# A change to a kernel

A Trainium2 kernel in Tile. Each change is traced through the code before it is run; then its result is given, and at the end why.

## The inputs

From the reference program:

~~~python
D_MODEL = 1024
BATCH = 1
SEQ = 1024
DEPTH = 1
MIX_WIDTH = D_MODEL
HEAD_DIM = 64
N_HEADS = (MIX_WIDTH // 2) // HEAD_DIM
N_KV_HEADS = 2
ATTN_WIDTH = N_HEADS * HEAD_DIM
KV_WIDTH = N_KV_HEADS * HEAD_DIM
CONV_CH = MIX_WIDTH - ATTN_WIDTH
CONV_GROUPS = CONV_CH // HEAD_DIM
CONV_W = 31
IN_WIDTH = ATTN_WIDTH + 2 * KV_WIDTH + 2 * CONV_CH
Q_BLOCK = 128
GRID_W = 64
ROPE_THETA = 10000.0
ROPE_AXIS_DIM = HEAD_DIM // 2
N_KEYS = 128
N_EXPERTS = N_KEYS * N_KEYS
PEER_HEADS = 8
PEER_DQ = 256
PEER_TOPK = 16
TOKEN_CHUNK = 128
EPS = 1e-6
kernel_name = "hybrid_conv_gqa_peer_encoder"
_drawn_inputs = setup_inputs
def setup_inputs(seed: int = 0) -> dict:
    key = jax.random.key(seed)
    ks = jax.random.split(key, 16)
    f32 = jnp.float32
    nrm = lambda k, shp, sc: jax.random.normal(k, shp, f32) * sc
    return {
        "x": nrm(ks[0], (BATCH, SEQ, D_MODEL), 1.0),
        "norm1_g": 1.0 + nrm(ks[1], (D_MODEL,), 0.02),
        "w_in": nrm(ks[2], (D_MODEL, IN_WIDTH), D_MODEL ** -0.5),
        "q_norm_g": 1.0 + nrm(ks[3], (HEAD_DIM,), 0.02),
        "k_norm_g": 1.0 + nrm(ks[4], (HEAD_DIM,), 0.02),
        "conv_dw": nrm(ks[5], (CONV_W, 1, CONV_CH), CONV_W ** -0.5),
        "conv_b": nrm(ks[6], (CONV_CH,), 0.01),
        "conv_ln_g": 1.0 + nrm(ks[7], (CONV_CH,), 0.02),
        "conv_ln_b": nrm(ks[8], (CONV_CH,), 0.01),
        "w_out": nrm(ks[9], (MIX_WIDTH, D_MODEL), MIX_WIDTH ** -0.5),
        "norm2_g": 1.0 + nrm(ks[10], (D_MODEL,), 0.02),
        "peer_wq": nrm(ks[11], (D_MODEL, PEER_HEADS * PEER_DQ), D_MODEL ** -0.5),
        "peer_keys": nrm(ks[12], (2, N_KEYS, PEER_DQ // 2), (PEER_DQ // 2) ** -0.5),
        "peer_u": nrm(ks[13], (N_EXPERTS, D_MODEL), D_MODEL ** -0.5),
        "peer_v": nrm(ks[14], (N_EXPERTS, D_MODEL), 0.3),
        "final_g": 1.0 + nrm(ks[15], (D_MODEL,), 0.02),
    }
def setup_inputs(seed=0):
    import zlib
    import numpy as np
    out = dict(_drawn_inputs(seed))
    spreads = {}
    factors = {'norm1_g': 3.265,
     'q_norm_g': 8.0,
     'k_norm_g': 8.0,
     'conv_b': 14.269,
     'conv_ln_g': 11.79,
     'conv_ln_b': 23.676,
     'norm2_g': 9.994,
     'final_g': 8.215}
    for name, (base, spread) in spreads.items():
        noise = np.random.default_rng([zlib.crc32(name.encode()), seed]).standard_normal(out[name].shape)
        drawn = base * np.exp(spread * noise) if base else spread * noise
        out[name] = __import__('jax').numpy.asarray(drawn.astype(out[name].dtype))
    for name, factor in factors.items():
        out[name] = (out[name] * factor).astype(out[name].dtype)
    return out
~~~

## The kernel

This version passes the check below. Parts that the changes do not touch are left out, as marked.

~~~python
from contextlib import ExitStack
import numpy as np
import concourse.bass as bass
import concourse.tile as tile
from concourse import mybir
import concourse._compat as _compat
def _warn_once_fixed(msg, *args, **kwargs):
    kwargs.pop("level", None)
_compat.warn_once_per_call_stack = _warn_once_fixed
_compat.log.warn_once_per_call_stack = _warn_once_fixed
try:
    import concourse.bass as _b
    _b.log.warn_once_per_call_stack = _warn_once_fixed
except Exception:
    pass
F32 = mybir.dt.float32
F32R = mybir.dt.float32r
BF = mybir.dt.bfloat16
I32 = mybir.dt.int32
U32 = mybir.dt.uint32
AF = mybir.ActivationFunctionType
ALU = mybir.AluOpType
AX = mybir.AxisListType
PSUM = bass.MemoryType.PSUM
RIGHT = "right"
DRAM = bass.MemoryType.DRAM
P = 128
D = 1024
T = 1024
NT = T // P
DC = D // P
NH = 8
HD = 64
CW = 31
PAD = (CW - 1) // 2
NCT = 4
PH = 8
NK = 128
KK = 16
EPS = 1e-6
NEG = -3.4028234663852886e38
NB = [KK // (a + 1) for a in range(KK)]
NCAND = sum(NB)
NG = 3
TB = 32
GCH = 4
NPERS = 4
K0 = 28
WIN = 2
MAN = True
NROW = 5
PGAT = 64
RB = 4
NACT = 0
def peer_block(tc, I, out, dbg=None):
    nc = tc.nc
    ctx = ExitStack()
    V, A, G, PE, SY = nc.vector, nc.scalar, nc.gpsimd, nc.tensor, nc.sync
    def f(ap):
        return ap.bitcast(F32)
    def bc(ap, n, axis):
        s = list(ap.shape)
        return ap.unsqueeze(axis).to_broadcast(s[:axis] + [n] + s[axis:])
    def row(name):
        a = I[name]
        return bass.AP(tensor=a.tensor, offset=a.offset, ap=[[0, P], [1, a.shape[-1]]])
    def chain(*gens):
        for g_ in gens:
            yield from g_
    const = ctx.enter_context(tc.tile_pool(name="const", bufs=1))
    small = ctx.enter_context(tc.tile_pool(name="small", bufs=4))
    dram = ctx.enter_context(tc.tile_pool(name="dram", bufs=1, space=DRAM))
    ident = const.tile([P, P], F32, name="ident")
    SY.dma_start(ident[:], I["ident"])
    ones = const.tile([P, P], F32, name="ones")
    V.memset(ones[:], 1.0)
    mhalf = const.tile([P, 16], F32, name="mhalf")
    V.memset(mhalf[:], -0.5)
    def rpow(dst, src, n, scale):
        m = small.tile([P, 16], F32, name="rp")
        G.tensor_scalar(m[:, :n], src, scale, EPS, op0=ALU.mult, op1=ALU.add)
        G.tensor_tensor(dst, m[:, :n], mhalf[:, :n], op=ALU.pow)
    def rms_scale(src, junk):
        ss = small.tile([P, 1], F32, name="ss")
        A.activation(junk, src, AF.Square, accum_out=ss[:])
        rs = small.tile([P, 1], F32, name="rs")
        rpow(rs[:], ss[:], 1, 1.0 / D)
        return rs
    def split(hi, lo, src, hi_eng=A, lo_eng=V):
        if hi_eng is A:
            A.copy(hi, src)
        else:
            hi_eng.tensor_copy(hi, src)
        lo_eng.tensor_tensor(lo, src, f(hi), op=ALU.subtract)
    def mm3(ps, ah, al, bh, bl, start, stop):
        PE.matmul(ps, ah, bh, start=start, stop=False)
        PE.matmul(ps, ah, bl, start=False, stop=False)
        PE.matmul(ps, al, bh, start=False, stop=stop)
    with ExitStack() as fr:
        qk = fr.enter_context(tc.tile_pool(name="qk", bufs=1))
        Q = qk.tile([P, NT, NH * HD], F32, name="Q")
        KP = qk.tile([P, 2, T], F32R, name="KP")
        VV = qk.tile([P, NT, 2 * HD], F32, name="VV")
        cw = qk.tile([P, NCT, CW], F32, name="cw")
        cvec = qk.tile([P, 3, NCT], F32, name="cvec")
        y = [qk.tile([P, T], F32, name=f"y{c}") for c in range(NCT)]
        cv = fr.enter_context(tc.tile_pool(name="cv", bufs=4))
        cm_ = fr.enter_context(tc.tile_pool(name="cm", bufs=1))
        hp = [None] * NCT
        def conv_tile(c):
# ... lines 111 to 117 left out
            else:
                A.activation(y[c][:], hp[c][:, 0:T], AF.Identity, bias=cvec[:, 0, c:c + 1], scale=cw[:, c, 0:1])
                for w in range(1, CW):
                    for o in (0, 512):
                        m = cm_.tile([P, 512], F32, name="cm", tag="cm", bufs=2)
# ... lines 123 to 126 left out
        class Side:
            def __init__(self, gen):
                self.gen, self.done = gen, False
            def adv(self, n):
                for _ in range(n):
                    if not self.done and next(self.gen, "end") == "end":
                        self.done = True
        with ExitStack() as st:
            a_ = st.enter_context(tc.tile_pool(name="A", bufs=1))
            ps = st.enter_context(tc.tile_pool(name="psA", bufs=2, space=PSUM))
            g1 = a_.tile([P, D], F32, name="g1")
            gq = a_.tile([P, 4, HD], F32, name="gq")
            HT = [[a_.tile([P, 2, 512], F32R, name=f"HT{p}_{i}", tag="hT", bufs=16) for i in range(8)] for p in range(2)]
            def hT(p, dc, t0, n):
                th, o = divmod(t0, 512)
                return HT[p][th * 4 + dc // 2][:, dc % 2, o:o + n]
            def prep(t):
                h = a_.tile([P, D], F32, name="h", tag="h", bufs=2)
# ... lines 145 to 147 left out
                jk = a_.tile([P, D], BF, name="jk", tag="jk", bufs=1)
                rs = rms_scale(h[:], jk[:])
                V.scalar_tensor_tensor(h[:], h[:], rs[:], g1[:], op0=ALU.mult, op1=ALU.mult)
                for q4 in range(2):
                    pt = ps.tile([P, 4, P], F32, name="ptA", tag="t")
# ... lines 153 to 160 left out
            PQ = {}
            def qkv(t):
                pq = ps.tile([P, 768], F32, name="pq", tag="big")
                for dc in range(DC):
                    for st3 in range(3):
                        for (n0, n1) in ((0, 512), (512, 768)):
                            PE.matmul(pq[:, n0:n1], hT((0, 0, 1)[st3], dc, t * P, P),
                                      WQ[(0, 1, 0)[st3]][dc // 2][:, dc % 2, n0:n1],
                                      start=dc == 0 and st3 == 0, stop=dc == DC - 1 and st3 == 2)
                PQ[t] = pq
            KR = {}
            def rope_(t):
                pq = PQ.pop(t)
                rope = a_.tile([P, 4, HD], F32, name="rope", tag="rope", bufs=2)
# ... lines 175 to 178 left out
                sq = a_.tile([P, 640], F32, name="sq", tag="nq", bufs=2)
                A.activation(sq[:], pq[:, :640], AF.Square)
                ss = small.tile([P, 10], F32, name="ss10")
                V.tensor_reduce(ss[:], sq[:].rearrange("p (h d) -> p h d", d=HD), axis=AX.X, op=ALU.add)
                rs10 = small.tile([P, 10], F32, name="rs10")
                rpow(rs10[:], ss[:], 10, 1.0 / HD)
                n = a_.tile([P, 10, HD], F32, name="nq", tag="nq", bufs=2)
                V.tensor_tensor(n[:], pq[:, :640].rearrange("p (h d) -> p h d", d=HD), bc(rs10[:], HD, 2), op=ALU.mult)
                A.copy(VV[:, t, :], pq[:, 640:768])
                t2 = a_.tile([P, 10, HD], F32, name="t2", tag="nq", bufs=2)
                kr = a_.tile([P, 2, HD], F32, name="kr", tag="kr", bufs=2)
# ... lines 190 to 199 left out
            def ktrans(t):
                kr = KR.pop(t)
                pk = ps.tile([P, 4, P], F32, name="pk", tag="t")
                kd = a_.tile([P, 2, 2, HD], F32, name="kd", tag="kd", bufs=1)
                V.tensor_copy(kd[:], bc(kr[:], 2, 2))
                for kv in range(2):
                    PE.transpose(pk[:, kv, :], kd[:, kv].rearrange("p a b -> p (a b)"), ident[:])
                dst = KP[:, :, t * P:(t + 1) * P]
                A.copy(dst, pk[:, 0:2, :])
                V.tensor_tensor(dst[HD:], pk[HD:, 0:2, :], f(dst[HD:]), op=ALU.subtract)
# ... lines 210 to 218 left out
            WAG = {}
            def load_ag(c):
                w = []
                for blk in (c, NCT + c):
                    hl = [a_.tile([P, DC, P], F32R, name="wag", tag="wqkv", bufs=8) for _ in range(2)]
                    for d0 in range(0, DC, 4):
                        raw = a_.tile([P, 4, P], F32, name="wr2", tag="wraw", bufs=1)
                        SY.dma_start(raw[:], I["w_ag"][blk, :, d0:d0 + 4, :])
                        split(hl[0][:, d0:d0 + 4, :], hl[1][:, d0:d0 + 4, :], raw[:])
                    w.append(hl)
                WAG[c] = w
            def aggate(c):
                w = WAG.pop(c)
                hpc = cv.tile([P, T + 2 * PAD], F32, name=f"hp{c}", tag="hp")
# ... lines 233 to 235 left out
                for th in range(2):
                    pa = ps.tile([P, 2, 512], F32, name="pa", tag="big")
# ... lines 238 to 241 left out
                    sg = a_.tile([P, 512], F32, name="sg", tag="jk", bufs=1)
# ... lines 243 to 267 left out
            WQ = [[a_.tile([P, 2, 768], F32R, name=f"wq{p}{j}", tag="wqkv", bufs=8) for j in range(4)] for p in range(2)]
            for j in range(DC):
                raw = a_.tile([P, 768], F32, name="wraw", tag="wraw", bufs=1)
# ... lines 271 to 288 left out
        xp = ctx.enter_context(tc.tile_pool(name="xp", bufs=1, side=RIGHT))
        X = xp.tile([P, NT, D], F32, name="X")
        for t in range(NT):
            SY.dma_start(X[:, t, :], I["x"][t * P:(t + 1) * P, :])
        with ExitStack() as st:
            b_ = st.enter_context(tc.tile_pool(name="B", bufs=1))
            ps = st.enter_context(tc.tile_pool(name="psB", bufs=1, space=PSUM))
            def layernorm_units():
                avg = b_.tile([P, P], F32, name="avg")
                V.memset(avg[:], 1.0 / 512)
                vv = small.tile([P, NT], F32, name="vv")
                for th in range(2):
                    s_ = slice(th * 512, th * 512 + 512)
                    pm = ps.tile([P, 512], F32, name="pm", tag="pt", bufs=3)
# ... lines 303 to 308 left out
                    for c in range(NCT):
                        q_ = b_.tile([P, 512], F32, name="csq", tag="csq", bufs=4)
                        A.activation(q_[:], y[c][:, s_], AF.Square)
                        sqs.append(q_)
                    pv = ps.tile([P, 512], F32, name="pv", tag="pt", bufs=3)
# ... lines 314 to 319 left out
                rv = small.tile([P, NT], F32, name="rv")
                rpow(rv[:], vv[:], NT, 1.0 / 512)
                for th in range(2):
                    s_ = slice(th * 512, th * 512 + 512)
                    pr = ps.tile([P, 512], F32, name="pr", tag="pt", bufs=3)
                    for t4 in range(4):
                        dg = b_.tile([P, P], F32, name="dg", tag="dg", bufs=2)
# ... lines 327 to 332 left out
            WO = {}
            def load_wo(c, pool, tag, bufs):
                raw = b_.tile([P, D], F32, name="woraw", tag="woraw", bufs=2)
                SY.dma_start(raw[:], I["w_out"][c])
                hl = [pool.tile([P, D], F32R, name=f"wo{c}{p}", tag=tag, bufs=bufs) for p in range(2)]
                split(hl[0][:], hl[1][:], raw[:], lo_eng=G)
                WO[c] = hl
            def outproj(t, src):
                mT = [b_.tile([P, 4, P], F32R, name=f"mT{p}", tag=f"mT{p}", bufs=2) for p in range(2)]
# ... lines 342 to 345 left out
                else:
                    c0 = 0
                    pt = ps.tile([P, 4, P], F32, name="pmT", tag="pt", bufs=3)
# ... lines 349 to 351 left out
                for n0 in (0, 512):
                    po = ps.tile([P, 512], F32, name="pwo", tag="pt", bufs=3)
# ... lines 354 to 358 left out
            def conv_side():
                for s_ in sides:
                    yield from s_.gen
                yield from layernorm_units()
                for c in (6, 7):
                    load_wo(c, cv, "hp", 4)
                    yield
                for t in range(NT):
                    yield from outproj(t, None)
# ... lines 368 to 373 left out
            def stage1(t, h):
                kv = h // (NH // 2)
                if h % 4 == 0:
                    ptq = ps.tile([P, 4, P], F32, name="ptq", tag="pt", bufs=3)
                    qh = b_.tile([P, 4, P], F32R, name="qh", tag="qh", bufs=2)
                    ql = b_.tile([P, 4, P], F32R, name="ql", tag="ql", bufs=2)
                    qd = b_.tile([P, 4, 2, HD], F32, name="qd", tag="qd", bufs=2)
# ... lines 381 to 385 left out
                if h == 0:
                    sums_[t] = small.tile([P, NH], F32, name="sums")
                qh, ql = qT[t, kv]
                S = ps.tile([P, T], F32, name="S", tag="S", bufs=2)
# ... lines 390 to 392 left out
                mx = small.tile([P, 1], F32, name="mx")
                V.tensor_reduce(mx[:], S[:], axis=AX.X, op=ALU.max, negate=True)
                Pm = b_.tile([P, T], F32, name="Pm", tag="Pm", bufs=2)
                A.activation(Pm[:], S[:], AF.Exp, bias=mx[:], accum_out=sums_[t][:, h:h + 1])
                Pm_[t, h] = Pm
            def stage2(t, h):
                kv = h // (NH // 2)
                Pm = Pm_.pop((t, h))
                if h == 0:
                    po_[t] = ps.tile([P, NH * HD], F32, name="po", tag="po", bufs=1)
                po = po_[t]
                PT = b_.tile([P, NT, P], F32, name="PT", tag="PT", bufs=2)
                for q4 in range(2):
                    pt = ps.tile([P, 4, P], F32, name="ptP", tag="pt", bufs=3)
# ... lines 407 to 415 left out
                if h == NH - 1:
                    rz = small.tile([P, NH], F32, name="rz")
                    V.reciprocal(rz[:], sums_[t][:])
                    mo = b_.tile([P, NH, HD], F32, name="mo", tag="mo", bufs=2)
# ... lines 420 to 424 left out
            for i in range(len(units)):
# ... lines 426 to 431 left out
                cside.adv(1)
            cside.adv(1000)
            for g_ in pend:
                for _ in g_:
                    pass
            if dbg is not None and "y" in dbg:
                for c in range(NCT):
                    SY.dma_start(dbg["y"][c], y[c][:])
    if dbg is not None and "x2" in dbg:
        SY.dma_start(dbg["x2"].rearrange("(t p) d -> p t d", p=P), X[:])
    if dbg is not None and dbg.get("stop") == "front":
        for t in range(NT):
            SY.dma_start(out[t * P:(t + 1) * P, :], X[:, t, :])
        ctx.close()
        return
    ND = NT - NG
    TD = ND * P
    SD = dram.tile([NT, P, 2 * PH, NK], F32, name="SD")
    GD = dram.tile([max(TD // TB, 1), P, NK, TB], F32, name="GD")
    HDm = dram.tile([K0, P, TD], F32, name="HDm")
    gp = ctx.enter_context(tc.tile_pool(name="gp", bufs=1))
    h_ = ExitStack()
    hp_ = h_.enter_context(tc.tile_pool(name="hnp", bufs=1))
    HN = [hp_.tile([P, DC, TD], F32R, name=f"HN{p}") for p in range(2)]
    u_ = ExitStack()
    tk = u_.enter_context(tc.tile_pool(name="tk", bufs=1))
    hng, ge, gg = [], [], []
    iota = tk.tile([P, NK], F32, name="iota")
    SY.dma_start(iota[:], I["iota"])
    w_ = ExitStack()
    wp = w_.enter_context(tc.tile_pool(name="wp", bufs=1))
    psw = w_.enter_context(tc.tile_pool(name="psW", bufs=1, space=PSUM))
    HG = [wp.tile([P, DC, NG * P], F32R, name=f"HG{p}") for p in range(2)] if NG else None
    g2 = wp.tile([P, D], F32, name="g2")
    SY.dma_start(g2[:], row("norm2_g"))
    keys = wp.tile([P, 2, NK], F32, name="keys")
    SY.dma_start(keys[:], I["keysT"])
    def hnorm(t):
        if t < NG:
            h = gp.tile([P, D], F32, name=f"hng{t}")
            hng.append(h)
        else:
            h = wp.tile([P, D], F32, name="hn", tag="hn", bufs=2)
        rs = rms_scale(X[:, t, :], h[:])
        V.scalar_tensor_tensor(h[:], X[:, t, :], rs[:], g2[:], op0=ALU.mult, op1=ALU.mult)
        if dbg is not None and "hn" in dbg:
            SY.dma_start(dbg["hn"][t * P:(t + 1) * P, :], h[:])
        dst, o = (HG, t * P) if t < NG else (HN, (t - NG) * P)
        for q4 in range(2):
            pt = psw.tile([P, 4, P], F32, name="ptH", tag="t", bufs=2)
            for j in range(4):
                PE.transpose(pt[:, j, :], h[:, (q4 * 4 + j) * P:(q4 * 4 + j + 1) * P], ident[:])
            split(dst[0][:, q4 * 4:q4 * 4 + 4, o:o + P], dst[1][:, q4 * 4:q4 * 4 + 4, o:o + P], pt[:])
    def scores(blk, qt, t0, n):
        sp = psw.tile([P, 4, NK], F32, name="sp", tag="s", bufs=2)
        for j in range(n):
            PE.matmul(sp[:, j, :], qt[:, j * P:(j + 1) * P], keys[:, blk % 2, :], start=True, stop=True)
        so = wp.tile([P, 4, NK], F32, name="so", tag="so", bufs=2)
        A.copy(so[:, :n, :], sp[:, :n, :])
        A.dma_start(SD[t0:t0 + n, :, blk, :].rearrange("t p n -> p t n"), so[:, :n, :])
    cuts = [(HN, a, NG + a, b) for a, b in (((0, 3), (3, ND - 3)) if ND in (5, 6) else [(a, min(4, ND - a)) for a in range(0, ND, 4)])]
    groups = ([(HG, 0, 0, NG)] if NG else []) + cuts
    for (src, o, t0, n) in groups:
        for t in range(t0, t0 + n):
            hnorm(t)
    for (src, o, t0, n) in groups:
        N = n * P
        prev = None
        for blk in range(2 * PH):
            raw = wp.tile([P, DC, P], F32, name="wqr", tag="wqr", bufs=2)
            SY.dma_start(raw[:], I["peer_wq"][blk])
            hl = [wp.tile([P, DC, P], F32R, name=f"wqh{p}", tag="wqh", bufs=4) for p in range(2)]
            split(hl[0][:], hl[1][:], raw[:], lo_eng=G if blk % 2 else V)
            pq = psw.tile([P, 512], F32, name="pqT", tag="q", bufs=2)
            for dc in range(DC):
                mm3(pq[:, :N], hl[0][:, dc, :], hl[1][:, dc, :], src[0][:, dc, o * P:o * P + N],
                    src[1][:, dc, o * P:o * P + N], dc == 0, dc == DC - 1)
            qt = wp.tile([P, 512], F32, name="qt", tag="qt", bufs=2)
            A.copy(qt[:, :N], pq[:, :N])
            if prev:
                scores(*prev)
            prev = (blk, qt, t0, n)
        scores(*prev)
    def top16(src, n, vals, idx):
        V.max(vals[:, 0:8], src)
        V.max_index(idx[:, 0:8], vals[:, 0:8], src)
        r = tk.tile([P, NK], F32, name="mr", tag="mr", bufs=2)
        V.match_replace(r[:, :n], vals[:, 0:8], src, NEG)
        V.max(vals[:, 8:16], r[:, :n])
        V.max_index(idx[:, 8:16], vals[:, 8:16], r[:, :n])
    TT = {}
    def topk_units(t):
        v = tk.tile([P, 2, PH, KK], F32, name="v12", tag="v12", bufs=2)
        ix = tk.tile([P, 2, PH, KK], U32, name="ix", tag="ix", bufs=2)
        for hd in range(PH):
            s = tk.tile([P, 2, NK], F32, name="s", tag="s", bufs=3)
            SY.dma_start(s[:], SD[t, :, 2 * hd:2 * hd + 2, :])
            for half in range(2):
                top16(s[:, half, :], NK, v[:, half, hd, :], ix[:, half, hd, :])
            yield
        xf = tk.tile([P, 2, PH, KK], F32, name="xf", tag="xf", bufs=1)
        V.tensor_copy(xf[:], ix[:])
        V.tensor_scalar(xf[:, 0], xf[:, 0], float(NK), None, op0=ALU.mult)
        cs = tk.tile([P, PH, NCAND], F32, name="cs", tag="cs", bufs=2)
        ci = tk.tile([P, PH, NCAND], F32, name="ci", tag="ci", bufs=2)
        for (dst, src) in ((cs, v), (ci, xf)):
            o = 0
            a = 0
            while a < KK:
                b = a
                while b < KK and NB[b] == NB[a]:
                    b += 1
                na, nb = b - a, NB[a]
                G.tensor_tensor(dst[:, :, o:o + na * nb].rearrange("p h (a b) -> p h a b", a=na),
                                bc(src[:, 0, :, a:b], nb, 3), bc(src[:, 1, :, 0:nb], na, 2), op=ALU.add)
                o += na * nb
                a = b
        yield
        tv = tk.tile([P, PH, KK], F32, name="tv", tag="tv", bufs=1)
        pi = tk.tile([P, PH, KK], U32, name="pi", tag="pi", bufs=1)
        for hd in range(PH):
            top16(cs[:, hd, :], NCAND, tv[:, hd, :], pi[:, hd, :])
        pf = tk.tile([P, PH, KK], F32, name="pf", tag="pf", bufs=1)
        V.tensor_copy(pf[:], pi[:])
        yield
        e = tk.tile([P, PH, KK], F32, name="e", tag="e", bufs=1)
        for hd in range(PH):
            eq = tk.tile([P, KK, NCAND], F32, name="eq", tag="eq", bufs=2)
# ... lines 560 to 565 left out
        d = tk.tile([P, PH, KK], F32, name="d", tag="d", bufs=1)
        V.tensor_tensor(d[:], tv[:], tv[:, :, 0:1].to_broadcast([P, PH, KK]), op=ALU.subtract)
        A.activation(d[:], d[:], AF.Exp)
        z = small.tile([P, PH], F32, name="z")
        V.tensor_reduce(z[:], d[:], axis=AX.X, op=ALU.add)
        rz = small.tile([P, PH], F32, name="rz2")
        V.reciprocal(rz[:], z[:])
        pool = gp if t < NG else tk
        g = pool.tile([P, PH * KK], F32, name=f"g{t}" if t < NG else "g", **({} if t < NG else dict(tag="g", bufs=1)))
        V.tensor_tensor(g[:].rearrange("p (h k) -> p h k", h=PH), d[:], bc(rz[:], KK, 2), op=ALU.mult)
        ei = pool.tile([P, PH * KK], I32, name=f"ei{t}" if t < NG else "ei", **({} if t < NG else dict(tag="ei", bufs=1)))
        V.tensor_copy(ei[:], e[:].rearrange("p h k -> p (h k)"))
        if dbg is not None and "e" in dbg:
            SY.dma_start(dbg["e"][t], e[:].rearrange("p h k -> p (h k)"))
            SY.dma_start(dbg["g"][t], g[:])
        if t < NG:
            ge.append(ei)
            gg.append(g)
        else:
            ii = tk.tile([P, 2, PH * KK], I32, name="ii", tag="ii", bufs=1)
            V.tensor_single_scalar(ii[:, 0, :], ei[:], 7, op=ALU.logical_shift_right)
            V.tensor_single_scalar(ii[:, 1, :], ei[:], NK - 1, op=ALU.bitwise_and)
            fi = tk.tile([P, 2, PH * KK], F32, name="fi", tag="fi", bufs=1)
            V.tensor_copy(fi[:], ii[:])
            pt = psu.tile([P, 3, P], F32, name="ptT", tag="g", bufs=2)
            for j, a in enumerate((fi[:, 0, :], fi[:, 1, :], g[:])):
                PE.transpose(pt[:, j, :], a, ident[:])
            tr = tk.tile([P, 4, P], F32, name="tr", tag="tr", bufs=2)
            A.copy(tr[:, 0:3, :], pt[:])
            A.activation(tr[:, 3, :], pt[:, 2, :], AF.Copy, scale=-1.0)
            TT[t] = tr
        yield
    gtop = Side(chain(*[topk_units(t) for t in range(NG)]))
    gtop.adv(10000)
    w_.close()
    rp = ctx.enter_context(tc.tile_pool(name="rp", bufs=1, side=RIGHT))
    up = u_.enter_context(tc.tile_pool(name="up", bufs=1))
    psu = u_.enter_context(tc.tile_pool(name="psU", bufs=1, space=PSUM))
    def gbuild_units(t):
        tr = TT[t]
        for b in range(P // TB):
            blk = [up.tile([P, NK // 2, TB], F32, name="gblk", tag="gblk", bufs=3) for _ in range(2)]
            for q in range(TB // 4):
                pg = psu.tile([P, 4, NK], F32, name="pg", tag="g", bufs=2)
                o1 = up.tile([P, 4, NK], F32, name="o1", tag="o1", bufs=2)
                o2 = up.tile([P, 4, NK], F32, name="o2", tag="o2", bufs=2)
                for j in range(4):
                    c = b * TB + q * 4 + j
                    if j >= NACT:
                        V.tensor_scalar(o1[:, j, :], iota[:], tr[:, 0, c:c + 1], tr[:, 2, c:c + 1],
                                        op0=ALU.is_equal, op1=ALU.mult)
                    else:
                        A.activation(o1[:, j, :], iota[:], AF.Abs, bias=tr[:, 0, c:c + 1], scale=-1.0)
                        A.activation(o1[:, j, :], o1[:, j, :], AF.Relu, bias=tr[:, 2, c:c + 1], scale=tr[:, 3, c:c + 1])
                    A.activation(o2[:, j, :], iota[:], AF.Abs, bias=tr[:, 1, c:c + 1], scale=-1.0)
                A.activation(o2[:], o2[:], AF.Relu, bias=1.0, scale=-1.0)
                for j in range(4):
                    PE.matmul(pg[:, j, :], o2[:, j, :], o1[:, j, :], start=True, stop=True)
                for k in range(2):
                    A.copy(blk[k][:, :, q * 4:q * 4 + 4].rearrange("p i t -> p t i"), pg[:, :, k * 64:k * 64 + 64])
                yield
            for k in range(2):
                A.dma_start(GD[(t - NG) * (P // TB) + b, :, k * 64:k * 64 + 64, :], blk[k][:])
    class Gather:
        def __init__(self):
            self.seq = [(ph, t, k) for t in range(NG) for ph in (0, 1) for k in range(P)]
            self.ni = self.nc = 0
            self.rows = {}
            self.hh, self.aa = {}, {}
        def issue(self):
            ph, t, k = self.seq[self.ni]
            r = rp.tile([P, D], F32, name="rows", tag="rows", bufs=NROW)
            G.indirect_dma_start(out=r[:], out_offset=None, in_=I["peer_v" if ph else "peer_u"],
                                 in_offset=bass.IndirectOffsetOnAxis(ap=ge[t][:, k:k + 1], axis=0))
            self.rows[self.ni] = r
            self.ni += 1
        def adv(self, n=1):
            for _ in range(n):
                if self.nc >= len(self.seq):
                    return
                while self.ni < len(self.seq) and self.ni < self.nc + NROW:
                    self.issue()
                ph, t, k = self.seq[self.nc]
                r = self.rows.pop(self.nc)
                self.nc += 1
                if ph == 0:
                    if k == 0:
                        self.hh[t] = gp.tile([P, P], F32, name=f"hh{t}")
                    jk = rp.tile([P, D], BF, name="gjk", tag="gjk", bufs=1)
                    V.scalar_tensor_tensor(jk[:], r[:], 1.0, hng[t][:], op0=ALU.mult, op1=ALU.mult,
                                           accum_out=self.hh[t][:, k:k + 1])
                    if k == P - 1:
                        aa = gp.tile([P, P], F32, name=f"aa{t}")
                        A.activation(aa[:], self.hh[t][:], AF.Gelu_apprx_tanh)
                        V.tensor_tensor(aa[:], aa[:], gg[t][:], op=ALU.mult)
                        self.aa[t] = aa
                else:
                    V.scalar_tensor_tensor(X[:, t, :], r[:], self.aa[t][:, k:k + 1], X[:, t, :], op0=ALU.mult, op1=ALU.add)
    def dense_side():
        for t in range(NG, NT):
            yield from topk_units(t)
            yield from gbuild_units(t)
    gat = Gather()
    den = Side(dense_side())
    nden = ND * (15 + P // 4)
    ngat = NG * 256
    def pace(side, n, i, d):
        side.adv(-(-n * (i + 1) // d) - (-(-n * i // d)))
    SW = (TD // 2 if TD > 512 else TD)
    segs = [(a, min(a + SW, TD)) for a in range(0, TD, SW)]
    UW = {}
    RAW = {}
    def uload(i, pool, bufs):
        raw = pool.tile([P, DC, P], F32, name="ur", tag="raw", bufs=bufs)
        SY.dma_start(raw[:], I["peer_uT"][i])
        RAW["u", i] = raw
    def usplit(i, pool):
        raw = RAW.pop(("u", i))
        uh = pool.tile([P, DC, P], F32R, name="uh", tag="uh", bufs=2)
        ul = pool.tile([P, DC, P], F32R, name="ul", tag="ul", bufs=2)
        split(uh[:], ul[:], raw[:], lo_eng=G if i % 2 else V)
        UW[i] = (uh, ul)
    def useg(i, hps, d0, d1):
        uh, ul = UW[i]
        for dc in range(d0, d1):
            for st3 in range(3):
                for j, (a, b) in enumerate(segs):
                    PE.matmul(hps[:, j, :b - a], (uh, uh, ul)[st3][:, dc, :], HN[(0, 1, 0)[st3]][:, dc, a:b],
                              start=dc == 0 and st3 == 0, stop=dc == DC - 1 and st3 == 2)
        if d1 == DC:
            UW.pop(i)
    def gelu_(hps, pool):
        ho = pool.tile([P, TD], F32, name="ho", tag="ho", bufs=2)
        A.activation(ho[:].rearrange("p (a b) -> p a b", a=len(segs)), hps[:, :len(segs), :SW], AF.Gelu_apprx_tanh)
        return ho
    uload(0, up, 2)
    usplit(0, up)
    uload(1, up, 2)
    for i in range(K0):
        if i + 2 < K0:
            uload(i + 2, up, 2)
        if i + 1 < K0:
            usplit(i + 1, up)
        pace(den, nden, i, K0)
        gat.adv(-(-PGAT * (i + 1) // K0) - (-(-PGAT * i // K0)))
        hps = psu.tile([P, 2, 512], F32, name="hps", tag="h", bufs=2)
        useg(i, hps, 0, DC)
        ho = gelu_(hps, up)
        A.dma_start(HDm[i], ho[:])
    den.adv(10000)
    u_.close()
    with ExitStack() as vs:
        vp = vs.enter_context(tc.tile_pool(name="vp", bufs=1))
        psv = vs.enter_context(tc.tile_pool(name="psV", bufs=1, space=PSUM))
        def final(t):
            o = rp.tile([P, D], F32, name="o", tag="rows", bufs=NROW)
            rs = rms_scale(X[:, t, :], o[:])
            V.scalar_tensor_tensor(o[:], X[:, t, :], rs[:], gf[:], op0=ALU.mult, op1=ALU.mult)
            SY.dma_start(out[t * P:(t + 1) * P, :], o[:])
        pairs = [(t, n) for t in range(ND) for n in (0, 512)]
        pers = pairs[:NPERS]
        rot = pairs[NPERS:]
        acc = [psv.tile([P, 512], F32, name=f"acc{j}") for j in range(len(pers))]
        HT_ = TD // 2
        NB2 = HT_ // TB
        gl = {}
        CH = {}
        AL = {}
        HO = {}
        def gload(i):
            for hf in range(2):
                gl[i, hf] = vp.tile([P, NB2, GCH, TB], F32, name="gl", tag="gl", bufs=3)
                SY.dma_start(gl[i, hf][:], GD[hf * NB2:(hf + 1) * NB2, :, i:i + GCH, :].rearrange("b p i t -> p b i t"))
        def vload(i):
            raw = vp.tile([P, D], F32, name="vr", tag="raw", bufs=RB)
            SY.dma_start(raw[:], I["peer_v"][i * P:(i + 1) * P, :])
            RAW["v", i] = raw
        def vsplit(i):
            raw = RAW.pop(("v", i))
            vh = vp.tile([P, D], F32R, name="vh", tag="vh", bufs=WIN + 1)
            vl = vp.tile([P, D], F32R, name="vl", tag="vl", bufs=WIN + 1)
            split(vh[:], vl[:], raw[:], lo_eng=G)
            CH[i] = (*AL[i], vh, vl)
        def hload(i):
            if i < K0:
                ho = vp.tile([P, TD], F32, name="ho", tag="ho", bufs=2)
                SY.dma_start(ho[:], HDm[i])
                HO[i] = ho
        def amake(i, mid=lambda: None):
            ho = HO.pop(i)
            for hf in range(2):
                o = ho[:, hf * HT_:(hf + 1) * HT_].rearrange("p (b t) -> p b t", t=TB)
                V.tensor_tensor(o, o, gl[i - i % GCH, hf][:, :, i % GCH, :], op=ALU.mult)
            ah = vp.tile([P, TD], F32R, name="ah", tag="ah", bufs=WIN + 1)
            al = vp.tile([P, TD], F32R, name="al", tag="al", bufs=WIN + 1)
            A.copy(ah[:], ho[:])
            mid()
            V.tensor_tensor(al[:], ho[:], f(ah[:]), op=ALU.subtract)
            AL[i] = (ah, al)
        def loads(i, u):
            if u < NK and u >= K0:
                uload(u, vp, RB)
            if i < NK:
                if i % GCH == 0:
                    gload(i)
                hload(i)
                vload(i)
        last = [-1] * len(rot)
        HP = {}
        def rotate(w, i):
            t, n = rot[w]
            todo = list(range(last[w] + 1, i + 1))
            last[w] = i
            if not todo:
                return
            pr = psv.tile([P, 512], F32, name="prot", tag="r", bufs=2)
            for c in todo:
                ah, al, vh, vl = CH[c]
                mm3(pr[:], ah[:, t * P:(t + 1) * P], al[:, t * P:(t + 1) * P], vh[:, n:n + 512],
                    vl[:, n:n + 512], c == todo[0], c == i)
            V.tensor_tensor(X[:, NG + t, n:n + 512], X[:, NG + t, n:n + 512], pr[:], op=ALU.add)
        if MAN:
            vs.enter_context(tc.manual_schedule())
        loads(0, -1)
        loads(1, -1)
        amake(0)
        vsplit(0)
        tot = K0 + 2 * (NK - K0)
        for i in range(NK):
            nx = i + 1
            hasu = K0 <= i + 2 < NK
            loads(i + 2, i + 4)
            wgt = (i + 1 if i < K0 else K0 + 2 * (i + 1 - K0))
            ng = PGAT + -(-(ngat - PGAT) * wgt // tot) - gat.nc
            gs = [0] * 6
            for j in range(ng):
                gs[(j * 6 // ng) % 6] += 1
            if nx in HP:
                HO[nx] = gelu_(HP.pop(nx), vp)
            gat.adv(gs[0])
            if nx < NK:
                amake(nx, lambda: gat.adv(gs[1]))
            else:
                gat.adv(gs[1])
            ah, al, vh, vl = CH[i]
            for j, (t, n) in enumerate(pers):
                mm3(acc[j][:], ah[:, t * P:(t + 1) * P], al[:, t * P:(t + 1) * P], vh[:, n:n + 512],
                    vl[:, n:n + 512], i == 0, i == NK - 1)
            if nx < NK:
                vsplit(nx)
            if K0 <= i + 3 < NK:
                usplit(i + 3, vp)
            rs_ = [w for w in range(len(rot)) if i % WIN == w % WIN or i == NK - 1]
            if hasu:
                HP[i + 2] = psv.tile([P, 2, 512], F32, name="hps", tag="h", bufs=1)
            cuts_ = [DC * j // len(rs_) for j in range(len(rs_) + 1)]
            for j, w in enumerate(rs_):
                rotate(w, i)
                gat.adv(gs[2 + j] if 2 + j < 6 else 0)
                if hasu:
                    useg(i + 2, HP[i + 2], cuts_[j], cuts_[j + 1])
            gat.adv(sum(gs[2 + len(rs_):]))
            CH.pop(i - WIN, None)
        gat.adv(10000)
        gf = rp.tile([P, D], F32, name="gf", tag="rows", bufs=NROW)
        SY.dma_start(gf[:], row("final_g"))
# ... lines 832 to 841 left out
def host_arrays(inputs):
# ... lines 843 to 861 left out
    r["iota"] = np.tile(np.arange(NK, dtype=np.float32), (P, 1))
# ... lines 863 to 866 left out
    cs = np.cos(ang.astype(np.float64)).astype(np.float32)
    sn = np.sin(ang.astype(np.float64)).astype(np.float32)
    C = np.concatenate([cs, cs], -1).reshape(T, HD)
    S = np.concatenate([-sn, sn], -1).reshape(T, HD)
    r["rope"] = c(np.stack([C, S], axis=1).reshape(NT, P, 2, HD))
    return r
def kernel(**inputs):
    import concourse.bacc as bacc
    from concourse.bass_utils import run_bass_kernel_spmd
    nc = bacc.Bacc("TRN2", target_bir_lowering=False, num_devices=1)
    arrays = host_arrays(inputs)
    aps = {n: nc.dram_tensor(n, a.shape, mybir.dt.from_np(a.dtype), kind="ExternalInput").ap() for n, a in arrays.items()}
    out = nc.dram_tensor("out", (T, D), F32, kind="ExternalOutput").ap()
    with tile.TileContext(nc) as tc:
        peer_block(tc, aps, out)
    r = run_bass_kernel_spmd(nc, [arrays], core_ids=[0])
    return r.results[0]["out"].reshape(1, T, D)
~~~

## The check

Each version is built for the chip and then run in the instruction-level simulator with its race detector on. The run must end, and the outputs must be finite and agree with the reference within bounds. A version can fail by a data race, a semaphore race, a deadlock, NaN or inf, wrong values, a read of memory that it has not written, or a refusal by the build. The simulator fills memory that was never written with NaN and refuses most reads of bytes that still belong to an earlier tile. Tile gives a tile its slot at its first write; tiles of one tag take their slots in the order in which the code first writes them, while other ready work may be reordered; a deadlock over slots is found when the kernel is built.

## Change 1, to the kernel above

~~~diff
--- before.py
+++ after.py
@@ -47,9 +47,11 @@
 NPERS = 4
 K0 = 28
 WIN = 2
+NVI = 5
+NSIDE = 110
 MAN = True
 NROW = 5
-PGAT = 64
+PGAT = 0
 RB = 4
 NACT = 0
 def peer_block(tc, I, out, dbg=None):
@@ -449,69 +451,71 @@
     SD = dram.tile([NT, P, 2 * PH, NK], F32, name="SD")
     GD = dram.tile([max(TD // TB, 1), P, NK, TB], F32, name="GD")
     HDm = dram.tile([K0, P, TD], F32, name="HDm")
+    HND = dram.tile([max(NG, 1), P, D], F32, name="HND")
     gp = ctx.enter_context(tc.tile_pool(name="gp", bufs=1))
     h_ = ExitStack()
     hp_ = h_.enter_context(tc.tile_pool(name="hnp", bufs=1))
     HN = [hp_.tile([P, DC, TD], F32R, name=f"HN{p}") for p in range(2)]
     u_ = ExitStack()
     tk = u_.enter_context(tc.tile_pool(name="tk", bufs=1))
+    up = u_.enter_context(tc.tile_pool(name="up", bufs=1))
+    psu = u_.enter_context(tc.tile_pool(name="psU", bufs=1, space=PSUM))
     hng, ge, gg = [], [], []
     iota = tk.tile([P, NK], F32, name="iota")
     SY.dma_start(iota[:], I["iota"])
-    w_ = ExitStack()
-    wp = w_.enter_context(tc.tile_pool(name="wp", bufs=1))
-    psw = w_.enter_context(tc.tile_pool(name="psW", bufs=1, space=PSUM))
-    HG = [wp.tile([P, DC, NG * P], F32R, name=f"HG{p}") for p in range(2)] if NG else None
-    g2 = wp.tile([P, D], F32, name="g2")
-    SY.dma_start(g2[:], row("norm2_g"))
-    keys = wp.tile([P, 2, NK], F32, name="keys")
+    keys = up.tile([P, 2, NK], F32, name="keys")
     SY.dma_start(keys[:], I["keysT"])
-    def hnorm(t):
-        if t < NG:
-            h = gp.tile([P, D], F32, name=f"hng{t}")
-            hng.append(h)
-        else:
-            h = wp.tile([P, D], F32, name="hn", tag="hn", bufs=2)
+    HG = [up.tile([P, DC, NG * P], F32R, name=f"HG{p}") for p in range(2)] if NG else None
+    def hnorm(t, wp, g2):
+        h = wp.tile([P, D], F32, name="hn", tag="hn", bufs=2)
         rs = rms_scale(X[:, t, :], h[:])
         V.scalar_tensor_tensor(h[:], X[:, t, :], rs[:], g2[:], op0=ALU.mult, op1=ALU.mult)
+        if t < NG:
+            A.dma_start(HND[t], h[:])
         if dbg is not None and "hn" in dbg:
             SY.dma_start(dbg["hn"][t * P:(t + 1) * P, :], h[:])
         dst, o = (HG, t * P) if t < NG else (HN, (t - NG) * P)
         for q4 in range(2):
-            pt = psw.tile([P, 4, P], F32, name="ptH", tag="t", bufs=2)
+            pt = psu.tile([P, 4, P], F32, name="ptH", tag="g", bufs=2)
             for j in range(4):
                 PE.transpose(pt[:, j, :], h[:, (q4 * 4 + j) * P:(q4 * 4 + j + 1) * P], ident[:])
             split(dst[0][:, q4 * 4:q4 * 4 + 4, o:o + P], dst[1][:, q4 * 4:q4 * 4 + 4, o:o + P], pt[:])
+    with tc.tile_pool(name="wp", bufs=1) as wp:
+        g2 = wp.tile([P, D], F32, name="g2")
+        SY.dma_start(g2[:], row("norm2_g"))
+        for t in (*range(NG, NT), *range(NG)):
+            hnorm(t, wp, g2)
+    gb = u_.enter_context(tc.tile_pool(name="gb", bufs=1))
     def scores(blk, qt, t0, n):
-        sp = psw.tile([P, 4, NK], F32, name="sp", tag="s", bufs=2)
+        sp = psu.tile([P, 4, NK], F32, name="sp", tag="s", bufs=2)
         for j in range(n):
             PE.matmul(sp[:, j, :], qt[:, j * P:(j + 1) * P], keys[:, blk % 2, :], start=True, stop=True)
-        so = wp.tile([P, 4, NK], F32, name="so", tag="so", bufs=2)
+        so = up.tile([P, 4, NK], F32, name="so", tag="so", bufs=1)
         A.copy(so[:, :n, :], sp[:, :n, :])
         A.dma_start(SD[t0:t0 + n, :, blk, :].rearrange("t p n -> p t n"), so[:, :n, :])
-    cuts = [(HN, a, NG + a, b) for a, b in (((0, 3), (3, ND - 3)) if ND in (5, 6) else [(a, min(4, ND - a)) for a in range(0, ND, 4)])]
-    groups = ([(HG, 0, 0, NG)] if NG else []) + cuts
-    for (src, o, t0, n) in groups:
-        for t in range(t0, t0 + n):
-            hnorm(t)
-    for (src, o, t0, n) in groups:
+    def wq_units(src, o, t0, n):
         N = n * P
         prev = None
         for blk in range(2 * PH):
-            raw = wp.tile([P, DC, P], F32, name="wqr", tag="wqr", bufs=2)
+            raw = up.tile([P, DC, P], F32, name="wqr", tag="raw", bufs=2)
             SY.dma_start(raw[:], I["peer_wq"][blk])
-            hl = [wp.tile([P, DC, P], F32R, name=f"wqh{p}", tag="wqh", bufs=4) for p in range(2)]
-            split(hl[0][:], hl[1][:], raw[:], lo_eng=G if blk % 2 else V)
-            pq = psw.tile([P, 512], F32, name="pqT", tag="q", bufs=2)
+            hi = up.tile([P, DC, P], F32R, name="wqh", tag="uh", bufs=2)
+            lo = up.tile([P, DC, P], F32R, name="wql", tag="ul", bufs=2)
+            split(hi[:], lo[:], raw[:], lo_eng=G)
+            pq = psu.tile([P, 2, 512], F32, name="pqT", tag="h", bufs=2)
             for dc in range(DC):
-                mm3(pq[:, :N], hl[0][:, dc, :], hl[1][:, dc, :], src[0][:, dc, o * P:o * P + N],
+                mm3(pq[:, 0, :N], hi[:, dc, :], lo[:, dc, :], src[0][:, dc, o * P:o * P + N],
                     src[1][:, dc, o * P:o * P + N], dc == 0, dc == DC - 1)
-            qt = wp.tile([P, 512], F32, name="qt", tag="qt", bufs=2)
-            A.copy(qt[:, :N], pq[:, :N])
+            qt = up.tile([P, 512], F32, name="qt", tag="qt", bufs=2)
+            A.copy(qt[:, :N], pq[:, 0, :N])
             if prev:
                 scores(*prev)
             prev = (blk, qt, t0, n)
+            yield blk
         scores(*prev)
+        yield 2 * PH
+    cuts = [(HN, a, NG + a, b) for a, b in (((0, 3), (3, ND - 3)) if ND in (5, 6) else [(a, min(4, ND - a)) for a in range(0, ND, 4)])]
+    groups = cuts + ([(HG, 0, 0, NG)] if NG else [])
     def top16(src, n, vals, idx):
         V.max(vals[:, 0:8], src)
         V.max_index(idx[:, 0:8], vals[:, 0:8], src)
@@ -520,20 +524,24 @@
         V.max(vals[:, 8:16], r[:, :n])
         V.max_index(idx[:, 8:16], vals[:, 8:16], r[:, :n])
     TT = {}
-    def topk_units(t):
-        v = tk.tile([P, 2, PH, KK], F32, name="v12", tag="v12", bufs=2)
-        ix = tk.tile([P, 2, PH, KK], U32, name="ix", tag="ix", bufs=2)
-        for hd in range(PH):
+    VI = {}
+    def topk1(t, hd):
+        if hd == 0:
+            VI[t] = (tk.tile([P, 2, PH, KK], F32, name="v12", tag="v12", bufs=NVI),
+                     tk.tile([P, 2, PH, KK], U32, name="ix", tag="ix", bufs=NVI))
+        v, ix = VI[t]
+        if True:
             s = tk.tile([P, 2, NK], F32, name="s", tag="s", bufs=3)
             SY.dma_start(s[:], SD[t, :, 2 * hd:2 * hd + 2, :])
             for half in range(2):
                 top16(s[:, half, :], NK, v[:, half, hd, :], ix[:, half, hd, :])
-            yield
+    def topk2(t):
+        v, ix = VI.pop(t)
         xf = tk.tile([P, 2, PH, KK], F32, name="xf", tag="xf", bufs=1)
         V.tensor_copy(xf[:], ix[:])
         V.tensor_scalar(xf[:, 0], xf[:, 0], float(NK), None, op0=ALU.mult)
-        cs = tk.tile([P, PH, NCAND], F32, name="cs", tag="cs", bufs=2)
-        ci = tk.tile([P, PH, NCAND], F32, name="ci", tag="ci", bufs=2)
+        cs = tk.tile([P, PH, NCAND], F32, name="cs", tag="cs", bufs=1)
+        ci = tk.tile([P, PH, NCAND], F32, name="ci", tag="ci", bufs=1)
         for (dst, src) in ((cs, v), (ci, xf)):
             o = 0
             a = 0
@@ -595,20 +603,14 @@
             A.activation(tr[:, 3, :], pt[:, 2, :], AF.Copy, scale=-1.0)
             TT[t] = tr
         yield
-    gtop = Side(chain(*[topk_units(t) for t in range(NG)]))
-    gtop.adv(10000)
-    w_.close()
-    rp = ctx.enter_context(tc.tile_pool(name="rp", bufs=1, side=RIGHT))
-    up = u_.enter_context(tc.tile_pool(name="up", bufs=1))
-    psu = u_.enter_context(tc.tile_pool(name="psU", bufs=1, space=PSUM))
     def gbuild_units(t):
         tr = TT[t]
         for b in range(P // TB):
-            blk = [up.tile([P, NK // 2, TB], F32, name="gblk", tag="gblk", bufs=3) for _ in range(2)]
+            blk = [gb.tile([P, NK // 2, TB], F32, name="gblk", tag="gblk", bufs=3) for _ in range(2)]
             for q in range(TB // 4):
                 pg = psu.tile([P, 4, NK], F32, name="pg", tag="g", bufs=2)
-                o1 = up.tile([P, 4, NK], F32, name="o1", tag="o1", bufs=2)
-                o2 = up.tile([P, 4, NK], F32, name="o2", tag="o2", bufs=2)
+                o1 = gb.tile([P, 4, NK], F32, name="o1", tag="o1", bufs=2)
+                o2 = gb.tile([P, 4, NK], F32, name="o2", tag="o2", bufs=2)
                 for j in range(4):
                     c = b * TB + q * 4 + j
                     if j >= NACT:
@@ -650,9 +652,11 @@
                 self.nc += 1
                 if ph == 0:
                     if k == 0:
+                        self.h = rp.tile([P, D], F32, name="hng", tag="hng", bufs=1)
+                        SY.dma_start(self.h[:], HND[t])
                         self.hh[t] = gp.tile([P, P], F32, name=f"hh{t}")
                     jk = rp.tile([P, D], BF, name="gjk", tag="gjk", bufs=1)
-                    V.scalar_tensor_tensor(jk[:], r[:], 1.0, hng[t][:], op0=ALU.mult, op1=ALU.mult,
+                    V.scalar_tensor_tensor(jk[:], r[:], 1.0, self.h[:], op0=ALU.mult, op1=ALU.mult,
                                            accum_out=self.hh[t][:, k:k + 1])
                     if k == P - 1:
                         aa = gp.tile([P, P], F32, name=f"aa{t}")
@@ -661,16 +665,8 @@
                         self.aa[t] = aa
                 else:
                     V.scalar_tensor_tensor(X[:, t, :], r[:], self.aa[t][:, k:k + 1], X[:, t, :], op0=ALU.mult, op1=ALU.add)
-    def dense_side():
-        for t in range(NG, NT):
-            yield from topk_units(t)
-            yield from gbuild_units(t)
     gat = Gather()
-    den = Side(dense_side())
-    nden = ND * (15 + P // 4)
     ngat = NG * 256
-    def pace(side, n, i, d):
-        side.adv(-(-n * (i + 1) // d) - (-(-n * i // d)))
     SW = (TD // 2 if TD > 512 else TD)
     segs = [(a, min(a + SW, TD)) for a in range(0, TD, SW)]
     UW = {}
@@ -683,7 +679,7 @@
         raw = RAW.pop(("u", i))
         uh = pool.tile([P, DC, P], F32R, name="uh", tag="uh", bufs=2)
         ul = pool.tile([P, DC, P], F32R, name="ul", tag="ul", bufs=2)
-        split(uh[:], ul[:], raw[:], lo_eng=G if i % 2 else V)
+        split(uh[:], ul[:], raw[:], lo_eng=G if (i % 2 or i < K0) else V)
         UW[i] = (uh, ul)
     def useg(i, hps, d0, d1):
         uh, ul = UW[i]
@@ -698,22 +694,53 @@
         ho = pool.tile([P, TD], F32, name="ho", tag="ho", bufs=2)
         A.activation(ho[:].rearrange("p (a b) -> p a b", a=len(segs)), hps[:, :len(segs), :SW], AF.Gelu_apprx_tanh)
         return ho
-    uload(0, up, 2)
-    usplit(0, up)
-    uload(1, up, 2)
-    for i in range(K0):
-        if i + 2 < K0:
-            uload(i + 2, up, 2)
-        if i + 1 < K0:
-            usplit(i + 1, up)
-        pace(den, nden, i, K0)
-        gat.adv(-(-PGAT * (i + 1) // K0) - (-(-PGAT * i // K0)))
+    def uchunk(i):
+        uload(i, up, 2)
+        usplit(i, up)
         hps = psu.tile([P, 2, 512], F32, name="hps", tag="h", bufs=2)
         useg(i, hps, 0, DC)
         ho = gelu_(hps, up)
         A.dma_start(HDm[i], ho[:])
-    den.adv(10000)
+    nu = 0
+    pendg = []
+    def drain(n):
+        for _ in range(n):
+            while pendg and next(pendg[0], "end") == "end":
+                pendg.pop(0)
+    def zip_units(a, b, ra, rb):
+        a, b = iter(a), iter(b)
+        da = db = False
+        while not (da and db):
+            for _ in range(ra):
+                da = da or next(a, "end") == "end"
+            for _ in range(rb):
+                db = db or next(b, "end") == "end"
+            yield
+    for gi, (src, o, t0, n) in enumerate(groups):
+        for blk in wq_units(src, o, t0, n):
+            if t0 >= NG and blk >= 2 and blk % 2 == 0:
+                for t in range(t0, t0 + n):
+                    topk1(t, blk // 2 - 1)
+    def topk12(t):
+        for hd in range(PH):
+            topk1(t, hd)
+            yield
+        yield from topk2(t)
+    def tail(order):
+        prev = iter(())
+        for t in order:
+            cur = topk2(t) if t >= NG else topk12(t)
+            yield from zip_units(cur, prev, 1, 4)
+            prev = gbuild_units(t) if t >= NG else iter(())
+        yield from prev
+    order = [*range(NG, NT), *range(NG)]
+    side = Side(tail(order))
+    for i in range(K0):
+        side.adv(-(-NSIDE * (i + 1) // K0) - (-(-NSIDE * i // K0)))
+        uchunk(i)
+    side.adv(10000)
     u_.close()
+    rp = ctx.enter_context(tc.tile_pool(name="rp", bufs=1, side=RIGHT))
     with ExitStack() as vs:
         vp = vs.enter_context(tc.tile_pool(name="vp", bufs=1))
         psv = vs.enter_context(tc.tile_pool(name="psV", bufs=1, space=PSUM))
~~~

### Trace

1. The hunks in order.
- Constants: `NVI = 5`, `NSIDE = 110` added; `PGAT` 64 to 0.
- PEER front: new DRAM tile `HND` [3,128,1024]; `up` and `psu` open early; `keys`, `HG` move to `up`; `hnorm` uses tag `hn` and PSUM tag `g`, and stores to `HND`; `wp` shrinks to `g2` and `hn`; new pool `gb`; `scores` uses `psu` tag `s` and `so` with bufs=1; `wq_units` shares tags `raw`, `uh`, `ul`, `h`; group order becomes dense first.
- `topk_units` splits into `topk1` (tags `v12`, `ix` with bufs 5, `s`) and `topk2` (`cs`, `ci` with bufs 1).
- `gtop` and the old pool openings go; `gblk`, `o1`, `o2` move to `gb`.
- `Gather.adv` loads `self.h` (tag `hng`, pool `rp`) from `HND[t]`.
- `dense_side` and `pace` are removed.
- `usplit`: the low half goes to GpSimd for i < 28.
- New driver: `uchunk`, `zip_units`, `tail`; `rp` opens after `u_.close()`.

2. PSUM. `psu` holds tag `g` (largest [P,4,128] fp32 = 2 KiB, 2 banks), `s` (2 banks) and `h` ([P,2,512], 2 banks × 2 = 4). That makes 8 of 8 banks, with `psw` gone and `psB` closed. `pq[:, 0, :N]` with N ≤ 384 lies in one bank. It fits exactly.

3. Engine legality. `split(hi, lo, raw, lo_eng=G)` in `wq_units` and `usplit` reads only `raw` and `hi`, both SBUF. The `split` in `hnorm` reads `pt` from PSUM with the default A and V engines. GpSimd gets no PSUM operand.

4. SBUF while `u_` is open, bytes per partition.
- `const` 512+512+64 = 1088; `X` 32768; `HN` 2×8×640×4 = 40960; `gp` g and ei 6×512 = 3072, plus hh and aa 3072 if the pool is sized whole.
- `small`: tags ×4 at about 32–64 bytes each, near 1.5 KiB.
- `tk`: iota 512, mr 1024, v12 5120, ix 5120, s 3072, xf 1024, cs and ci 1600 each (NCAND = 16+8+5+4+3+2+2+2+8 = 50), tv, pi, pf, e, d, g, ei 3584, eq 6400, ii and fi 2048, tr 4096: 35200.
- `up`: keys 1024, HG 2×12288 = 24576, so 2048, raw 8192, uh 8192, ul 8192, qt 4096, ho 5120: 61440.
- `gb`: gblk 3×8192 = 24576, o1 4096, o2 4096: 32768. `wp` (12288) closes before `gb` opens.
- Total 1088+1536+32768+40960+6144+35200+61440+32768 = 211904 against about 208 KiB. The margin is about 1 KiB, and `small` is an estimate; lines 560 to 565 are left out and may hold tiles.

5. SBUF in the last phase. const 1088, small 1536, X 32768, HN 40960, gp 6144, `rp` rows 20480 + gjk 2048 + hng 4096 = 26624, `vp` gl 3×5120 = 15360, raw 16384, vh and vl 24576, ho 5120, ah and al 15360, uh and ul 16384 = 93184. The total is 202304, and `gp` lost the 12288 of `hng{t}`. Room remains.

6. Pool order. `rp` is opened on the right side after `xp` and entered in `ctx`. Is `rp` named before it exists? `Gather()` only builds lists, and no `gat.adv` remains before `u_.close()`. The first `rp.tile` comes in the `NK` loop. With `PGAT = 0`, `ng` at i=0 is ceil(768/228) = 4, so `j * 6 // ng` runs only for ng > 0.

7. `SD` writes before reads. In `wq_units`, trip blk calls `scores` for blk−1, then yields blk. At blk=2, blocks 0 and 1 are written and `topk1(t, 0)` reads `SD[t, :, 0:2, :]`. At blk=8, blocks up to 7 are written and head 3 reads 6:8. At blk=14, head 6 reads 12:14, written up to 13. After `scores(*prev)` for block 15, `yield 2 * PH` gives head 7, blocks 14:16. Groups are (t0=3, n=3), (t0=6, n=2), (t0=0, n=3). `SD` is a DRAM pool tile, so Tile tracks the write and the read. Every read follows its writer in the trace.

8. Tags `v12` and `ix`. Tiles t=3..7 take all five slots in the groups loop. The sixth, t=0, is first written in `topk12(0)` inside `tail`, after `topk2(3)` has read and popped `VI[3]`. No cycle arises.

9. `tr`, bufs=2, and `TT`. `zip_units(cur, prev, 1, 4)` loops until both are exhausted, so `gbuild_units(t)` starts only after `topk2(t)` has set `TT[t]`. During zip (topk2(5), gbuild(4)), `tr(5)` needs the slot of `tr(3)`, whose readers ended in the previous zip. `tr(4)` stays live in the other slot. `gbuild_units(7)` runs beside `topk12(0)`; then `prev` is empty. If NSIDE falls short, `side.adv(10000)` finishes the rest.

10. Tag `g` shared by `ptT` and `pg`. Between yields each tile is written and fully read: `ptT` by transposes, then `A.copy` and `A.activation`; `pg` by four matmuls, then two copies. No tile of this tag is held across a yield. The `gblk` pair stays live across yields with 3 slots; block b+1's second tile takes the slot freed by `A.dma_start(GD[...], blk[k][:])`, traced earlier. `cs` and `ci` with bufs=1 cross yields, but only one `topk2` runs at a time.

11. Shared tags `raw`, `uh`, `ul`, `h`. `wq_units` finishes all groups before `uchunk(0)`. Each trip writes and consumes its tiles in turn. `qt` with 2 slots: trip blk writes `qt(blk)` while `qt(blk−1)` is read by `scores`, and `qt(blk−2)` was read the trip before. `so` with one slot waits for its own DMA. The shapes match: [P,8,128] in all three weight tags.

12. `HND`. `hnorm` writes `A.dma_start(HND[t], h[:])` after the normalising op. `Gather.adv` reads it at `k == 0` with `SY.dma_start(self.h[:], HND[t])`, inside the manual schedule. The tag has one slot. `self.h` for t=0 is read at sequence positions 0..127; the load for t=1 is traced at position 256, after all those readers. Does it block the SP queue? It waits on VectorE ops traced 128 steps earlier, which depend only on earlier-traced work. The values equal the old `hng[t]`. `ge` and `gg` are appended in order 0, 1, 2.

13. `HDm` and `GD`. All 28 `uchunk` calls write `HDm[i]`, and all `gbuild_units` for t=3..7 write `GD` blocks 0..19 before `hload` and `gload` are traced. The last phase still calls `uload(u)` for u ≥ 28 as before.

14. Weighing. No fault is certain. The nearest possible failure is a build refusal for SBUF: 211904 bytes of about 208 KiB, with padding and left-out tiles uncounted. The riskiest new access is the interleaved read of `SD[t, :, 2*hd:2*hd+2, :]`, closed by `topk1(t, blk // 2 - 1)` under `blk >= 2 and blk % 2 == 0`. The forecast is a pass, with a space refusal the likeliest alternative.

Verdict before the run: it passes the check (chance of passing: 62 in 100).

### Result

The version deadlocked.

~~~text
DeadlockException: Deadlock detected!
Tile gl_24360 (needed by I-24361, InstDMACopy from kernel.py::765) is waiting for a slot of tag 'gl' (without tag= or offset=, a tile's tag is its name) of pool 'vp' (bufs=3); all of that tag's slots are held by gl_23804, gl_23806, gl_24358.
Tile rows_24375 (needed by I-24378, InstDMACopy from kernel.py::640) is waiting for a slot of tag 'rows' (without tag= or offset=, a tile's tag is its name) of pool 'rp' (bufs=5); all of that tag's slots are held by rows_24272, rows_24297, rows_24328, rows_24351, rows_24366.
Tile prot_24472 (needed by I-24473, InstMatmult from kernel.py::98) is waiting for a slot of tag 'r' of pool 'psV' (bufs=2); all of that tag's slots are held by prot_24414, prot_24440.
If the tiles on a line above must be live at the same time, raise bufs= for their tag or give some of them another tag.
  line 907, in kernel: with tile.TileContext(nc) as tc:
~~~

## Trying a fix

Inside the manual schedule each queue keeps traced order. At i=89 the quota is 768·152/228 = 512, so i=90 consumes position 512 first: t=2, ph=0, k=0. That trip calls `loads(92, 94)`; `gload(92)` puts gl_24358 in the third slot, while gl_24360 waits on SyncE for gl_23804 or gl_23806, read last in `amake(91)`. The added `SY.dma_start(self.h[:], HND[t])` comes next, behind that wait, and VectorE needs `self.h` before it reaches `amake(91)`: a cycle. The five rows slots and both prot slots are held because VectorE has stopped. Position 256 falls at i=52, which has no `gload`; position 0 is harmless too. The repair takes this load off the SyncE queue. ScalarE's queue holds only earlier-traced needs there, and no buffer is added.

~~~diff
--- before.py
+++ after.py
@@ -654,5 +654,5 @@
                     if k == 0:
                         self.h = rp.tile([P, D], F32, name="hng", tag="hng", bufs=1)
-                        SY.dma_start(self.h[:], HND[t])
+                        A.dma_start(self.h[:], HND[t])
                         self.hh[t] = gp.tile([P, P], F32, name=f"hh{t}")
                     jk = rp.tile([P, D], BF, name="gjk", tag="gjk", bufs=1)
~~~

On ScalarE's queue the load waits for the write of `HND[t]` and for the previous `hng` readers, all traced earlier, so VectorE can reach `amake(91)` and free a `gl` slot. SyncE then resumes; its later loads serve the next trips. Space and tile counts stay the same. The remaining risk is a race or wrong value that the deadlock hid in the rearranged front, which the trace found sound. A pass is likely. Chance of passing: 88 in 100.

The patched version passed the check.

The pass confirms that moving the `self.h` load off SyncE breaks the cycle, though the patched version was not run on a chip. It cures the fault and keeps the whole change. The load now takes a place in ScalarE's queue, ahead of the copy in `amake`. A fourth slot for `gl` would also remove the forward wait, at 5120 bytes per partition; no run tested that.

## Why change 1 failed

The deciding rule is that a wait holds up whatever stands behind it in its queue. The Trainium skill's page "DMA: Bandwidth & Descriptors" says that a DMA's wait happens on the issuing sequencer before dispatch, and "PSUM — Partial Sum Buffer" says that VectorE's queue is strict FIFO. That `tc.manual_schedule()` keeps trace order is inferred from the message and borne out by the run. The passing kernel had the same forward wait on `gl`, but `hng[t]` stayed in SBUF, so no gather step ahead of `amake` needed a later SyncE load.

On a chip. The build stops while the instructions are being ordered, so no program exists and nothing reaches a chip.

The trace in hindsight. Step 12 stopped short: "Does it block the SP queue? It waits on VectorE ops traced 128 steps earlier, which depend only on earlier-traced work." It tested what the new load waits for itself, not what stands ahead of it on the same queue.

Step 5 counted "gl 3×5120" for space, and no step ran that tag's slots. The printed `for hf in range(2)` with `bufs=3`, and `loads(i + 2, i + 4)` above `amake(nx, ...)`, show a forward wait on each later group. Step 12 named position 256 and left out position 512.

The gap from 127 to 256 is 129 steps, not 128. The sums in steps 4 and 5 recount correctly. The space refusal feared in step 14 did not occur, and the patched version has the same tiles.

To carry over. When a change adds a DMA to a queue inside a manually scheduled loop, list the earlier DMAs on that queue that wait for work traced after them, such as the read that frees a slot. Then compute for every trip that issues the new DMA whether that work stands behind the new DMA's consumer, on the same engine or through a chain of waits over several queues.
